# A change to a kernel

A Trainium2 kernel in Tile for eight cores. Each change is traced through the code before it is run; then its result is given, and at the end why.

## The inputs

From the reference program:

~~~python
D_MODEL = 1024
BATCH = 1
SEQ = 256
DEPTH = 1
CHUNK = 64
EPS = 1e-6
GDN_HEADS = 8
GDN_DK = 128
GDN_DV = 128
GDN_QK = GDN_HEADS * GDN_DK
GDN_V = GDN_HEADS * GDN_DV
CONV_W = 4
RWKV_HEAD = 64
RWKV_WIDTH = D_MODEL
RWKV_HEADS = RWKV_WIDTH // RWKV_HEAD
DECAY_LORA = 64
AAA_LORA = 64
GATE_LORA = 128
RWKV_GN_EPS = 64e-5
GDN_QKV_COLS = 2 * GDN_QK + GDN_V
RWKV_COLS = 3 * RWKV_WIDTH + DECAY_LORA + AAA_LORA + GATE_LORA
IN_WIDTHS = (GDN_QKV_COLS, GDN_V, GDN_HEADS, GDN_HEADS, RWKV_COLS, D_MODEL, D_MODEL)
N_IN_COLS = GDN_QKV_COLS + GDN_V + 2 * GDN_HEADS + RWKV_COLS + 2 * D_MODEL
N_EXPERTS = 32
TOP_K = 4
D_FF = D_MODEL
SWIGLU_ALPHA = 1.702
SWIGLU_LIMIT = 7.0
MOE_BLOCK = 128
kernel_name = "hybrid_gdn_rwkv7_moe_block"
~~~

The reference program's inputs, by name, type and shape, before any split over the cores:

~~~text
x: bfloat16 [1, 256, 1024]
norm_mix: bfloat16 [1, 1024]
w_in: bfloat16 [1, 1024, 9488]
gdn_conv: bfloat16 [1, 4, 3072]
gdn_A_log: bfloat16 [1, 8]
gdn_dt_bias: bfloat16 [1, 8]
gdn_norm: bfloat16 [1, 128]
rwkv_mu: bfloat16 [1, 3328]
rwkv_w0: bfloat16 [1, 1024]
rwkv_w2: bfloat16 [1, 64, 1024]
rwkv_a0: bfloat16 [1, 1024]
rwkv_a2: bfloat16 [1, 64, 1024]
rwkv_g2: bfloat16 [1, 128, 1024]
rwkv_k_k: bfloat16 [1, 1024]
rwkv_k_a: bfloat16 [1, 1024]
rwkv_r_k: bfloat16 [1, 16, 64]
rwkv_ln_w: bfloat16 [1, 1024]
rwkv_ln_b: bfloat16 [1, 1024]
proj_a: bfloat16 [1, 1024, 1024]
proj_b: bfloat16 [1, 1024, 1024]
w_out: bfloat16 [1, 1024, 1024]
norm_ffn: bfloat16 [1, 1024]
router_w: bfloat16 [1, 1024, 32]
router_b: bfloat16 [1, 32]
w_gate_up: bfloat16 [1, 32, 1024, 2048]
b_gate_up: bfloat16 [1, 32, 2048]
w_down: bfloat16 [1, 32, 1024, 1024]
b_down: bfloat16 [1, 32, 1024]
norm_final: bfloat16 [1024]
~~~

## The kernel

This version passes the check below. Parts that the changes do not touch are left out, as marked.

~~~python
import numpy as np
import ml_dtypes
from concourse import mybir
import concourse.bass as bass
AF = mybir.ActivationFunctionType
ALU = mybir.AluOpType
AX = mybir.AxisListType
bf = mybir.dt.bfloat16
f32 = mybir.dt.float32
E8 = ("core_a", "core_b", "hbm")
P = 128
LAM = float(np.exp(-0.5))
CAP = 64
GROUP = [list(range(8))]
def input_shard_spec():
    last = (None, E8)
    return {
        "gdn_A_log": last, "gdn_dt_bias": last,
        "rwkv_w0": last, "rwkv_a0": last, "rwkv_k_k": last, "rwkv_k_a": last,
        "rwkv_ln_w": last, "rwkv_ln_b": last,
        "rwkv_r_k": (None, E8, None),
        "rwkv_w2": (None, None, E8), "rwkv_a2": (None, None, E8), "rwkv_g2": (None, None, E8),
# ... lines 23 to 27 left out
def _consts():
    i = np.arange(P)
    ident = np.eye(P)
    blk64 = (i[:, None] // 64 == i[None, :] // 64) * 1.0
# ... lines 32 to 41 left out
    iota = np.tile(np.arange(P)[None, :], (P, 1)) * 1.0
# ... lines 43 to 48 left out
def dbg(name, ap):
    pass
def kernel(tc, ins, outs):
    nc = tc.nc
    V, A, G, PE, SP = nc.vector, nc.scalar, nc.gpsimd, nc.tensor, nc.sync
# ... lines 54 to 67 left out
    ):
        def bank(dtype=f32):
            n = 512 if dtype == f32 else 1024
            return psp.tile([P, n], dtype, tag="ps", name="ps")
        gt = {}
        dt_ = {}
        def load_g(e, pool):
            t = pool.tile([P, 8, 2048], bf, tag=f"g{e}", name=f"g{e}")
            for m in range(8):
                SP.dma_start(out=t[:, :, m * 256:(m + 1) * 256],
                             in_=wg[0, e][:, m * 256:(m + 1) * 256].rearrange("(k p) f -> p k f", p=P))
            gt[e] = t
        def load_d(e, pool, tag):
            t = pool.tile([P, 8, 1024], bf, tag=tag, name=f"d{e}")
            for k in range(0, 8, 2):
                SP.dma_start(out=t[:, k:k + 2, :],
                             in_=wd[0, e][k * P:(k + 2) * P].rearrange("(k p) f -> p k f", p=P))
            dt_[e] = t
        cpb = per.tile([P, 3 * P], bf, name="cpb")
        cpf = per.tile([P, 3 * P], f32, name="cpf")
        identb, triB, onesB = cpb[:, 0:P], cpb[:, P:2 * P], cpb[:, 2 * P:3 * P]
        identf, blk4, iota = cpf[:, 0:P], cpf[:, P:2 * P], cpf[:, 2 * P:3 * P]
        prm = per.tile([P, 64], f32, name="prm")
        bgu = per.tile([P, 2, 32], f32, name="bgu")
        own = per.tile([P, 1], f32, name="own")
        nfin = per.tile([P, 256], bf, name="nfin")
        rbB = per.tile([P, 32], bf, name="rbB")
        bd = per.tile([4, 1024], bf, name="bd")
        eps6 = per.tile([P, 1], f32, name="eps6")
        epsg = per.tile([P, 1], f32, name="epsg")
        qsc = per.tile([P, 1], f32, name="qsc")
        V.memset(eps6[:], 1e-6)
        V.memset(epsg[:], 64e-5)
        V.memset(qsc[:], float(-0.5 * np.log(128.0)))
        xsel = per.tile([P, 8, 4 * CAP], bf, name="xsel")
        SgT = per.tile([P, 2, 2, P], bf, name="SgT")
        GT = per.tile([4, 2, P], bf, name="GT")
        yacc = per.tile([P, 2, 1024], bf, name="yacc")
        mix_cm = tc.sbuf_pool(name="mix", bufs=1)
        mix = mix_cm.__enter__()
        def T(shape, dtype=f32, name="t", tag=None):
            return mix.tile(shape, dtype, name=name, tag=tag or name)
        win = T([P, 8, 1424], bf, "win")
        x_sb = T([P, 2, 1024], bf, "x_sb", "big4a")
        for tt in range(2):
# ... lines 113 to 117 left out
        A.dma_start(out=rows[25:33], in_=ins["norm_mix"][0].rearrange("(r c) -> r c", c=P))
        SP.dma_start(out=rows[0:3], in_=mu[0:3072].rearrange("(r c) -> r c", c=1024)[:, bass.ds(spid * P, P)])
        A.dma_start(out=rows[3:5], in_=mu[3072:3328].rearrange("(r c) -> r c", c=P))
        win_v = ins["w_in"][0].rearrange("(k p) c -> p k c", p=P)
        A.dma_start(out=win[:, :, 0:256], in_=win_v[:, :, 7184:7440])
        for r, nm in ((5, "rwkv_w0"), (6, "rwkv_a0"), (7, "rwkv_k_k"), (8, "rwkv_k_a"), (10, "rwkv_ln_w"),
                      (11, "rwkv_ln_b"), (24, "gdn_norm")):
            A.dma_start(out=rows[r:r + 1], in_=ins[nm][:, :])
        A.dma_start(out=rows[9:10], in_=ins["rwkv_r_k"][0].rearrange("h n -> (h n)").unsqueeze(0))
# ... lines 127 to 129 left out
        A.dma_start(out=rows[33:41], in_=ins["norm_ffn"][0].rearrange("(r c) -> r c", c=P))
# ... lines 131 to 134 left out
        A.dma_start(out=win[:, :, 1408:1424], in_=win_v[:, :, 4096:4112])
        cmb = T([P, 12 * P], bf, "cmb")
        A.dma_start(out=cmb[:], in_=d_mb[:])
        blk64 = cmb[:, 0:P]
# ... lines 139 to 141 left out
        A.dma_start(out=tri_f[:], in_=d_mf[:])
        wa2 = T([P, 2, P], bf, "wa2")
        V.memset(wa2[:], 0.0)
        A.dma_start(out=wa2[0:64, 0], in_=ins["rwkv_w2"][0])
        A.dma_start(out=wa2[64:128, 1], in_=ins["rwkv_a2"][0])
        g2 = T([P, P], bf, "g2")
        A.dma_start(out=g2[:], in_=ins["rwkv_g2"][0])
        alog = T([P, 2], bf, "alog")
        A.dma_start(out=alog[:, 0:1], in_=ins["gdn_A_log"].partition_broadcast(P) if False else ins["gdn_A_log"][0:1, 0:1].to_broadcast([P, 1]))
        A.dma_start(out=alog[:, 1:2], in_=ins["gdn_dt_bias"][0:1, 0:1].to_broadcast([P, 1]))
# ... lines 152 to 164 left out
        for tt in range(2):
# ... lines 166 to 168 left out
        SP.dma_start(out=bgr[:], in_=ins["b_gate_up"][0].rearrange("e (m c) -> (e m) c", c=256))
        load_g(0, wres)
        load_d(0, wres, "d03")
        tp = bank(bf)
        PE.transpose(tp[:, 0:42], rows[:], identb[0:42, 0:42])
        V.tensor_copy(out=prm[:, 0:42], in_=tp[:, 0:42])
        V.tensor_scalar(out=prm[:, 42:47], in0=prm[:, 0:5], scalar1=-1.0, scalar2=1.0, op0=ALU.mult, op1=ALU.add)
        V.tensor_scalar(out=prm[:, 47:49], in0=prm[:, 5:7], scalar1=-1.0, scalar2=None, op0=ALU.mult)
        V.tensor_scalar(out=prm[:, 49:50], in0=prm[:, 8:9], scalar1=-1.0, scalar2=1.0, op0=ALU.mult, op1=ALU.add)
# ... lines 178 to 180 left out
        V.tensor_copy(out=bgu[:].rearrange("p h m -> p (h m)"), in_=tpb[:, 0:64])
        def col(i):
            return prm[:, i:i + 1]
        ss = T([P, 2], f32, "ss")
        junk = T([P, 1024], bf, "junk")
        A.activation(out=junk[:], in_=x_sb[:, 0], func=AF.Square, accum_out=ss[:, 0:1])
        A.activation(out=junk[:], in_=x_sb[:, 1], func=AF.Square, accum_out=ss[:, 1:2])
        rstd = T([P, 2], f32, "rstd")
        A.activation(out=rstd[:], in_=ss[:], func=AF.Ln, scale=1.0 / 1024, bias=eps6[:])
        A.activation(out=rstd[:], in_=rstd[:], func=AF.Exp, scale=-0.5)
        xs = T([P, 2, 1024], bf, "xs", "big4b")
        hT = T([P, 8, 256], bf, "hT", "hT")
        for tt in range(2):
            V.tensor_scalar(out=xs[:, tt], in0=x_sb[:, tt], scalar1=rstd[:, tt:tt + 1], scalar2=None, op0=ALU.mult)
            pst = bank(bf)
            for k in range(8):
                PE.transpose(pst[:, k * P:(k + 1) * P], xs[:, tt, k * P:(k + 1) * P], identb)
            for hh in range(2):
                V.tensor_tensor(out=hT[:, hh * 4:hh * 4 + 4, tt * P:(tt + 1) * P],
                                in0=pst[:, hh * 512:(hh + 1) * 512].rearrange("p (k c) -> p k c", c=P),
                                in1=prm[:, 25 + hh * 4:29 + hh * 4].unsqueeze(2).to_broadcast([P, 4, P]), op=ALU.mult)
        def inproj(c0):
            ps = bank()
            for k in range(8):
                PE.matmul(ps[:, 0:256], win[:, k, c0:c0 + P], hT[:, k, :], start=(k == 0), stop=(k == 7))
            return ps[:, 0:256]
        def sigm(dst, src, bias=None, scale=-1.0, eng=None):
            kw = {} if bias is None else {"bias": bias}
            A.activation(out=dst, in_=src, func=AF.Exp, scale=scale, **kw)
            V.tensor_scalar(out=dst, in0=dst, scalar1=1.0, scalar2=None, op0=ALU.add)
            V.reciprocal(out=dst, in_=dst)
        shA = T([P, 5, 257], f32, "shA")
        V.memset(shA[:, :, 0:1], 0.0)
        def mix_shift(ps, i, dst):
            A.activation(out=shA[:, i, 1:257], in_=ps, func=AF.Copy, scale=col(i))
            V.scalar_tensor_tensor(out=dst, in0=ps, scalar=col(42 + i), in1=shA[:, i, 0:256], op0=ALU.mult, op1=ALU.add)
        ps = inproj(0)
        wa = T([P, 256], f32, "wa")
        mix_shift(ps, 3, wa[:])
        lo = T([P, 256], bf, "lo")
        tw = T([64, 256], f32, "tw")
        sigm(tw[:], wa[0:64], scale=-2.0)
        V.tensor_scalar(out=lo[0:64], in0=tw[:], scalar1=2.0, scalar2=-1.0, op0=ALU.mult, op1=ALU.add)
        V.tensor_copy(out=lo[64:128], in_=wa[64:128])
        ps = inproj(128)
        xg = T([P, 256], f32, "xg")
        mix_shift(ps, 4, xg[:])
        sigm(xg[:], xg[:])
        sxg = T([P, 256], bf, "sxg")
        V.tensor_copy(out=sxg[:], in_=xg[:])
        rkv = []
        for i, nm in enumerate(("rT", "kraw", "vT")):
# ... lines 233 to 236 left out
        rT, kraw, vT = rkv
        ps = bank()
# ... lines 239 to 241 left out
        ps = bank()
        PE.matmul(ps[:, 0:256], wa2[:, 1], lo[:], start=True, stop=True)
        aa = T([P, 256], f32, "aa")
        sigm(aa[:], ps[:, 0:256], bias=col(48))
        ps = bank()
        PE.matmul(ps[:, 0:256], g2[:], sxg[:], start=True, stop=True)
        gg = T([P, 256], f32, "gg")
        A.copy(out=gg[:], in_=ps[:, 0:256])
        onesf = T([P, P], f32, "onesf")
        V.memset(onesf[:], 1.0)
        cs = T([P, 2, 129], f32, "cs")
# ... lines 253 to 255 left out
        bpn = T([P, 6], f32, "bpn")
# ... lines 257 to 260 left out
            V.tensor_scalar(out=bpn[:, 2 + c:3 + c], in0=cs[:, c, 64:65], scalar1=-LAM, scalar2=None, op0=ALU.mult)
            A.activation(out=Ep[:, c], in_=cs[:, c], func=AF.Exp, scale=-LAM, bias=bpn[:, c:c + 1])
            A.activation(out=En[:, c], in_=cs[:, c, 1:129], func=AF.Exp, scale=LAM, bias=bpn[:, 2 + c:3 + c])
        V.tensor_tensor(out=bpn[:, 4:5], in0=cs[:, 0, 64:65], in1=cs[:, 1, 64:65], op=ALU.subtract)
        V.tensor_tensor(out=bpn[:, 5:6], in0=bpn[:, 4:5], in1=cs[:, 0, 128:129], op=ALU.subtract)
        sc1 = T([P, 1], f32, "sc1")
        A.activation(out=sc1[:], in_=bpn[:, 5:6], func=AF.Exp, scale=LAM)
        kkr = T([P, 256], f32, "kkr")
        V.tensor_scalar(out=kkr[:], in0=kraw[:], scalar1=col(7), scalar2=None, op0=ALU.mult)
        sq = T([P, 256], bf, "sq")
        A.activation(out=sq[:], in_=kkr[:], func=AF.Square)
        ps = bank()
        PE.matmul(ps[:, 0:256], blk64, sq[:], start=True, stop=True)
        rs = T([P, 256], f32, "rs")
        A.activation(out=rs[:], in_=ps[:, 0:256], func=AF.Ln, bias=eps6[:])
        A.activation(out=rs[:], in_=rs[:], func=AF.Exp, scale=-0.5)
        V.tensor_tensor(out=kkr[:], in0=kkr[:], in1=rs[:], op=ALU.mult)
        kp = T([P, 256], f32, "kp")
        V.tensor_scalar(out=kp[:], in0=aa[:], scalar1=col(8), scalar2=col(49), op0=ALU.mult, op1=ALU.add)
        V.tensor_tensor(out=kp[:], in0=kp[:], in1=kraw[:], op=ALU.mult)
        V.tensor_tensor(out=aa[:], in0=aa[:], in1=kkr[:], op=ALU.mult)
        ar = T([P, 2, 2, P], bf, "ar")
        bT = T([P, 2, P], bf, "bT")
        kT_ = T([P, 2, P], bf, "kT_")
        def c2(t):
            return t[:].rearrange("p (c t) -> p c t", c=2)
        V.tensor_tensor(out=ar[:, :, 0], in0=c2(kkr), in1=Ep[:, :, 0:128], op=ALU.mult)
        V.tensor_tensor(out=ar[:, :, 1], in0=c2(rT), in1=Ep[:, :, 1:129], op=ALU.mult)
        V.tensor_tensor(out=bT[:], in0=c2(aa), in1=En[:], op=ALU.mult)
        V.tensor_tensor(out=kT_[:], in0=c2(kp), in1=En[:], op=ALU.mult)
        rk = T([P, 256], f32, "rk")
        V.tensor_tensor(out=rk[:], in0=rT[:], in1=kp[:], op=ALU.mult)
        rkb = T([P, 256], bf, "rkb")
        V.tensor_scalar(out=rkb[:], in0=rk[:], scalar1=col(9), scalar2=None, op0=ALU.mult)
        ps = bank()
        PE.matmul(ps[:, 0:256], blk64, rkb[:], start=True, stop=True)
        bon = T([P, 256], f32, "bon")
        V.tensor_tensor(out=bon[:], in0=ps[:, 0:256], in1=vT[:], op=ALU.mult)
        vTb = T([P, 256], bf, "vTb")
        G.tensor_copy(out=vTb[:], in_=vT[:])
        diag = T([P, 12, P], bf, "diag")
        for n in range(12):
            G.tensor_scalar(out=diag[:, n], in0=identb, scalar1=col(12 + n), scalar2=None, op0=ALU.mult)
        pad = T([P, 3, 259], bf, "pad")
        G.memset(pad[:, :, 0:3], 0.0)
        qkv = []
        for n in range(3):
# ... lines 308 to 314 left out
            if n < 2:
# ... lines 316 to 323 left out
                    A.activation(out=rsn[:], in_=rsn[:], func=AF.Exp, scale=-0.5, bias=qsc[:])
                else:
                    A.activation(out=rsn[:], in_=rsn[:], func=AF.Exp, scale=-0.5)
                t = T([P, 2, P], bf, f"qk{n}")
                V.tensor_tensor(out=t[:].rearrange("p c t -> p (c t)"), in0=sg[:], in1=rsn[:], op=ALU.mult)
            else:
                t = T([P, 2, P], bf, "gv")
                V.tensor_tensor(out=t[:].rearrange("p c t -> p (c t)"), in0=sg[:], in1=ps2[:, 0:256], op=ALU.mult)
            qkv.append(t)
        qT, kT, gvT = qkv
        ps = bank()
        for tt in range(2):
# ... lines 336 to 339 left out
        V.tensor_copy(out=ab[:].rearrange("p t c -> p (t c)"), in_=ps[:, 0:32])
        beta = T([P, 2], f32, "beta")
        araw = T([P, 2], f32, "araw")
        V.tensor_copy(out=beta[:], in_=ab[:, :, bass.ds(vpid, 1)].rearrange("p t o -> p (t o)"))
        V.tensor_copy(out=araw[:], in_=ab[:, :, bass.ds(vpid + 8, 1)].rearrange("p t o -> p (t o)"))
        sigm(beta[:], beta[:])
        alf = T([P, 2], f32, "alf")
        V.tensor_copy(out=alf[:], in_=alog[:])
        nA = T([P, 1], f32, "nA")
        A.activation(out=nA[:], in_=alf[:, 0:1], func=AF.Exp)
        V.tensor_scalar(out=araw[:], in0=araw[:], scalar1=alf[:, 1:2], scalar2=None, op0=ALU.add)
        sp_ = T([P, 2], f32, "sp_")
        A.activation(out=sp_[:], in_=araw[:], func=AF.Abs)
        A.activation(out=sp_[:], in_=sp_[:], func=AF.Exp, scale=-1.0)
        A.activation(out=sp_[:], in_=sp_[:], func=AF.Ln, bias=1.0)
        V.scalar_tensor_tensor(out=sp_[:], in0=araw[:], scalar=0.0, in1=sp_[:], op0=ALU.max, op1=ALU.add)
        gl_ = T([P, 2], f32, "gl_")
        V.tensor_scalar(out=gl_[:], in0=sp_[:], scalar1=nA[:], scalar2=-1.0, op0=ALU.mult, op1=ALU.mult)
# ... lines 358 to 364 left out
        V.tensor_copy(out=gc[:], in_=psg[:, 256:258])
        DT = T([P, 2, P], f32, "DT")
        DL = T([P, 2, P], f32, "DL")
# ... lines 368 to 372 left out
        A.activation(out=DT[:], in_=DT[:], func=AF.Exp)
        A.activation(out=DL[:], in_=DL[:], func=AF.Exp, scale=-1.0)
        egr = T([P, P], f32, "egr")
        A.activation(out=egr[:], in_=psg[:, P:2 * P], func=AF.Exp)
        kdc = T([P, 1], f32, "kdc")
        kds = T([P, 1], f32, "kds")
        V.tensor_copy(out=kdc[:], in_=psg[:, 127:128])
        A.activation(out=kds[:], in_=gc[:, 0:1], func=AF.Exp, scale=-1.0, bias=kdc[:])
        kbs = T([P, 1], f32, "kbs")
        A.activation(out=kbs[:], in_=gc[:, 1:2], func=AF.Exp)
        V.tensor_tensor(out=kbs[:], in0=kbs[:], in1=beta[:, 1:2], op=ALU.mult)
        for c in range(2):
            G.tensor_tensor(out=DT[:, c], in0=DT[:, c], in1=rwmask[:, 2 * P:3 * P], op=ALU.mult)
            G.tensor_tensor(out=DL[:, c], in0=DL[:, c], in1=rwmask[:, 0:P], op=ALU.mult)
        qdT = T([P, P], bf, "qdT")
        V.tensor_tensor(out=qdT[:], in0=qT[:, 1], in1=egr[:], op=ALU.mult)
        gates3 = []
        for n in range(3):
# ... lines 391 to 394 left out
                V.tensor_tensor(out=sg[:], in0=sg[:], in1=ps, op=ALU.mult)
            gates3.append(sg)
        sz, sga, sgb = gates3
        Mg = T([P, 2, P], bf, "Mg")
        atT = T([P, 2, P], bf, "atT")
        for c in range(2):
            ps = bank()
            PE.matmul(ps[:, 0:P], kT[:, c], kT[:, c], start=True, stop=True)
            PE.matmul(ps[:, P:2 * P], kT[:, c], qT[:, c], start=True, stop=True)
            V.scalar_tensor_tensor(out=Mg[:, c], in0=ps[:, 0:P], scalar=beta[:, c:c + 1], in1=DL[:, c],
                                   op0=ALU.mult, op1=ALU.mult)
            V.tensor_tensor(out=atT[:, c], in0=ps[:, P:2 * P], in1=DT[:, c], op=ALU.mult)
        RM = T([P, 4, 4, P], bf, "RM")
        for c in range(2):
            for h in range(2):
                s = 2 * c + h
# ... lines 411 to 413 left out
                PE.matmul(ps[:, P:3 * P], kT_[hs_, c], ar[hs_, c].rearrange("p a t -> p (a t)"), start=True, stop=True)
                PE.matmul(ps[:, 3 * P:4 * P], bT[hs_, c], ar[hs_, c, 1], start=True, stop=True)
                V.tensor_tensor(out=RM[:, s].rearrange("p a t -> p (a t)"), in0=ps[:], in1=rwmask, op=ALU.mult)
        ktok0 = T([P, P], bf, "ktok0")
        ktok1 = T([P, P], bf, "ktok1")
        bvt = T([P, 2, P], bf, "bvt")
        ps = bank(bf)
        PE.transpose(ps[:, 0:P], kT[:, 0], identb)
        PE.transpose(ps[:, P:2 * P], kT[:, 1], identb)
        PE.transpose(ps[:, 2 * P:3 * P], gvT[:, 0], identb)
        PE.transpose(ps[:, 3 * P:4 * P], gvT[:, 1], identb)
        V.tensor_scalar(out=ktok0[:], in0=ps[:, 0:P], scalar1=kds[:], scalar2=None, op0=ALU.mult)
        V.tensor_scalar(out=ktok1[:], in0=ps[:, P:2 * P], scalar1=kbs[:], scalar2=None, op0=ALU.mult)
        for c in range(2):
            V.tensor_scalar(out=bvt[:, c], in0=ps[:, (2 + c) * P:(3 + c) * P], scalar1=beta[:, c:c + 1], scalar2=None,
                            op0=ALU.mult)
        rtok = T([P, 5, P], bf, "rtok")
        ps = bank(bf)
        for n, src in enumerate((vTb[:, 0:P], vTb[:, P:2 * P], kT_[:, 0], ar[:, 1, 0], bT[:, 0])):
            PE.transpose(ps[:, n * P:(n + 1) * P], src, identb)
        A.copy(out=rtok[:, 0:4].rearrange("p a t -> p (a t)"), in_=ps[:, 0:512])
        A.activation(out=rtok[:, 4], in_=ps[:, 512:640], func=AF.Copy, scale=-1.0)
        AV = T([P, 4, 64], bf, "AV")
        ps = bank()
        for s in range(4):
            c, h = s // 2, s % 2
            PE.matmul(ps[:, s * 64:(s + 1) * 64], RM[:, s, 1], rtok[:, c, h * 64:(h + 1) * 64], start=True, stop=True)
        A.copy(out=AV[:].rearrange("p s v -> p (s v)"), in_=ps[:, 0:256])
        def solve(Ms, nm):
            n = len(Ms)
            nb = (2 * n + 3) // 4
            X = Y = [identb] * n
            for li in range(7):
                last = li == 6
                mk = lev[:, li * P:(li + 1) * P]
                R = mix.tile([P, n, P], bf, name=f"R{nm}", tag=f"R{nm}", bufs=2)
                ps = bank()
                for s in range(n):
                    PE.matmul(ps[:, s * P:(s + 1) * P], Ms[s], Y[s], start=True, stop=True)
                V.tensor_tensor(out=R[:], in0=ps[:, 0:n * P].rearrange("p (s t) -> p s t", t=P),
                                in1=mk.unsqueeze(1).to_broadcast([P, n, P]), op=ALU.mult)
                XY = mix.tile([P, 2, n, P], bf, name=f"Y{nm}", tag=f"Y{nm}", bufs=2)
                psy = bank()
                for s in range(n):
                    PE.matmul(psy[:, s * P:(s + 1) * P], identb, Y[s], start=True, stop=False)
                    PE.matmul(psy[:, s * P:(s + 1) * P], X[s], R[:, s], start=False, stop=True)
                A.copy(out=XY[:, 0].rearrange("p s t -> p (s t)"), in_=psy[:, 0:n * P])
                if not last:
                    psx = bank()
                    for s in range(n):
                        PE.matmul(psx[:, s * P:(s + 1) * P], identb, X[s], start=True, stop=False)
                        PE.matmul(psx[:, s * P:(s + 1) * P], R[:, s], X[s], start=False, stop=True)
                    V.tensor_copy(out=XY[:, 1].rearrange("p s t -> p (s t)"), in_=psx[:, 0:n * P])
                Y = [XY[:, 0, s] for s in range(n)]
                X = [XY[:, 1, s] for s in range(n)]
            return Y
        YG = solve([Mg[:, 0], Mg[:, 1]], "g")
        YR = solve([RM[:, s, 0] for s in range(4)], "r")
        po = bank()
        ps = bank()
        PE.matmul(ps[:, 0:P], YG[0], bvt[:, 0], start=True, stop=True)
        PE.matmul(ps[:, P:2 * P], ktok1[:], YG[1], start=True, stop=True)
        vn0 = T([P, P], bf, "vn0")
        V.tensor_copy(out=vn0[:], in_=ps[:, 0:P])
        wT = T([P, P], bf, "wT")
        A.activation(out=wT[:], in_=ps[:, P:2 * P], func=AF.Copy, scale=-1.0)
        PE.matmul(po[:, 0:P], atT[:, 0], vn0[:], start=True, stop=True)
        ps = bank()
        PE.matmul(ps[:, 0:P], ktok0[:], vn0[:], start=True, stop=True)
        S1 = T([P, P], bf, "S1")
        V.tensor_copy(out=S1[:], in_=ps[:, 0:P])
        ps = bank()
        PE.matmul(ps[:, 0:P], YG[1], bvt[:, 1], start=True, stop=False)
        PE.matmul(ps[:, 0:P], wT[:], S1[:], start=False, stop=True)
        vn1 = T([P, P], bf, "vn1")
        V.tensor_copy(out=vn1[:], in_=ps[:, 0:P])
        PE.matmul(po[:, P:2 * P], qdT[:], S1[:], start=True, stop=False)
        PE.matmul(po[:, P:2 * P], atT[:, 1], vn1[:], start=False, stop=True)
        ssg = T([P, 2], f32, "ssg")
        for c in range(2):
            A.activation(out=junk[:, 0:P], in_=po[:, c * P:(c + 1) * P], func=AF.Square, accum_out=ssg[:, c:c + 1])
        A.activation(out=ssg[:], in_=ssg[:], func=AF.Ln, scale=1.0 / 128, bias=eps6[:])
        A.activation(out=ssg[:], in_=ssg[:], func=AF.Exp, scale=-0.5)
        on = T([P, 2, P], bf, "on")
        for c in range(2):
            V.tensor_scalar(out=on[:, c], in0=po[:, c * P:(c + 1) * P], scalar1=ssg[:, c:c + 1], scalar2=None, op0=ALU.mult)
        yab = T([P, 2, 256], bf, "yab")
        ps = bank(bf)
        for c in range(2):
            PE.transpose(ps[:, c * P:(c + 1) * P], on[:, c], identb)
        V.scalar_tensor_tensor(out=yab[:, 0], in0=ps[:, 0:256], scalar=col(24), in1=sz[:], op0=ALU.mult, op1=ALU.mult)
        ro = bank()
        ps = bank()
        for h in range(2):
            PE.matmul(ps[:, h * 64:(h + 1) * 64], YR[h], AV[:, h], start=True, stop=True)
        U0 = T([P, P], bf, "U0")
        V.tensor_copy(out=U0[:], in_=ps[:, 0:P])
        for h in range(2):
            hv = slice(h * 64, (h + 1) * 64)
            PE.matmul(ro[:, hv], RM[:, h, 2], rtok[:, 0, hv], start=True, stop=False)
            PE.matmul(ro[:, hv], RM[:, h, 3], U0[:, hv], start=False, stop=True)
        ps = bank()
        PE.matmul(ps[:, 0:P], rtok[:, 2], rtok[:, 0], start=True, stop=False)
        PE.matmul(ps[:, 0:P], rtok[:, 4], U0[:], start=False, stop=True)
        Sbd = T([P, P], bf, "Sbd")
        V.scalar_tensor_tensor(out=Sbd[:], in0=ps[:, 0:P], scalar=sc1[:], in1=blk64, op0=ALU.mult, op1=ALU.mult)
        ps = bank()
        for h in range(2):
            hv = slice(h * 64, (h + 1) * 64)
            PE.matmul(ps[:, h * P:(h + 1) * P], rtok[:, 3], YR[2 + h], start=True, stop=True)
        WT = T([P, P], bf, "WT")
        A.copy(out=WT[0:64], in_=ps[0:64, 0:P])
        A.copy(out=WT[64:128], in_=ps[64:128, P:2 * P])
        ps = bank()
        for h in range(2):
            hv = slice(h * 64, (h + 1) * 64)
            PE.matmul(ps[:, hv], WT[:], Sbd[:, hv], start=True, stop=False)
            PE.matmul(ps[:, hv], YR[2 + h], AV[:, 2 + h], start=False, stop=True)
        U1 = T([P, P], bf, "U1")
        V.tensor_copy(out=U1[:], in_=ps[:, 0:P])
        for h in range(2):
            hv = slice(h * 64, (h + 1) * 64)
            ov = slice(P + h * 64, P + (h + 1) * 64)
            PE.matmul(ro[:, ov], ar[:, 1, 1], Sbd[:, hv], start=True, stop=False)
            PE.matmul(ro[:, ov], RM[:, 2 + h, 2], rtok[:, 1, hv], start=False, stop=False)
            PE.matmul(ro[:, ov], RM[:, 2 + h, 3], U1[:, hv], start=False, stop=True)
        st = T([P, 4, 6], f32, "st")
# ... lines 541 to 544 left out
        rsr = T([P, 4], f32, "rsr")
        A.activation(out=rsr[:], in_=mv[:, :, 1:2].rearrange("p s o -> p (s o)"), func=AF.Ln, bias=epsg[:])
        A.activation(out=rsr[:], in_=rsr[:], func=AF.Exp, scale=-0.5)
        orn = T([P, 4, 64], bf, "orn")
        for s in range(4):
            V.tensor_scalar(out=orn[:, s], in0=ro[:, s * 64:(s + 1) * 64], scalar1=mv[:, s, 0:1], scalar2=rsr[:, s:s + 1],
                            op0=ALU.subtract, op1=ALU.mult)
        ps = bank(bf)
        for c in range(2):
            PE.transpose(ps[:, c * P:(c + 1) * P], orn[:, 2 * c:2 * c + 2].rearrange("p s v -> p (s v)"), identb)
        yb = T([P, 256], f32, "yb")
        V.tensor_scalar(out=yb[:], in0=ps[:, 0:256], scalar1=col(10), scalar2=col(11), op0=ALU.mult, op1=ALU.add)
        V.tensor_tensor(out=yb[:], in0=yb[:], in1=bon[:], op=ALU.add)
        V.tensor_tensor(out=yab[:, 1], in0=yb[:], in1=gg[:], op=ALU.mult)
        dbg("yab", yab[:].rearrange("p a t -> p (a t)"))
        def bcast(dst, src, pat, sem_sets):
            pass
        yall = T([P, 8, 2, 256], bf, "yall")
        with tc.collective(replica_groups=GROUP, shared_outs=[yall[:]], sems=1) as cc:
            (recv,) = cc.sems
            inc = cc.remote_dma_broadcast_einops(yall[:].rearrange("p r a t -> p r (a t)"), yab[:].rearrange("p a t -> p (a t)"),
# ... lines 566 to 570 left out
            for k in range(8):
                PE.matmul(ps[:, 0:256], wpa[:, a, k], yall[:, k, a], start=(k == 0), stop=(k == 7))
            V.tensor_tensor(out=mgt[:, a], in0=ps[:, 0:256], in1=gsb[:], op=ALU.mult)
        mT = T([P, 256], bf, "mT")
        V.tensor_tensor(out=mT[:], in0=mgt[:, 0], in1=mgt[:, 1], op=ALU.add)
        dbg("mT", mT[:])
        mall = T([P, 8, 256], bf, "mall", "hT")
        with tc.collective(replica_groups=GROUP, shared_outs=[mall[:]], sems=1) as cc:
            (recv,) = cc.sems
            inc = cc.remote_dma_broadcast_einops(mall[:], mT[:], remote_sem=recv, repeat="R p f -> S p R f")
            cc.wait_inc(recv, inc, acquire=[mall[:]])
        x2 = T([P, 2, P], f32, "x2")
        ps = bank()
        for tt in range(2):
            for k in range(8):
                PE.matmul(ps[:, tt * P:(tt + 1) * P], mall[:, k, tt * P:(tt + 1) * P], wo[:, k], start=(k == 0), stop=(k == 7))
        V.tensor_tensor(out=x2[:].rearrange("p t c -> p (t c)"), in0=ps[:, 0:256], in1=xown[:].rearrange("p t c -> p (t c)"), op=ALU.add)
        x2b = T([P, 2, P], bf, "x2b")
        V.tensor_copy(out=x2b[:], in_=x2[:])
        lg = T([P, 2, 33], f32, "lg")
        for tt in range(2):
            A.activation(out=junk[:, 0:P], in_=x2[:, tt], func=AF.Square, accum_out=lg[:, tt, 32:33])
        rwf = T([P, 32], f32, "rwf")
        V.tensor_scalar(out=rwf[:], in0=rwb[:], scalar1=col(41), scalar2=None, op0=ALU.mult)
        ps = bank()
        for tt in range(2):
            PE.transpose(ps[:, tt * P:(tt + 1) * P], x2[:, tt], identf)
        x2T = T([P, 256], f32, "x2T")
        A.copy(out=x2T[:], in_=ps[:, 0:256])
        ps = bank()
        for tt in range(2):
            PE.matmul(ps[:, tt * 32:(tt + 1) * 32], x2T[:, tt * P:(tt + 1) * P], rwf[:], start=True, stop=True)
        V.tensor_copy(out=lg[:, :, 0:32], in_=ps[:, 0:64].rearrange("p (t c) -> p t c", t=2))
# ... lines 604 to 614 left out
        V.tensor_reduce(out=ls[:], in_=lgall[:].rearrange("p r c -> p c r"), axis=AX.X, op=ALU.add)
        lsv = ls[:].rearrange("p (t c) -> p t c", t=2)
        r2 = T([P, 2], f32, "r2")
        A.activation(out=r2[:], in_=lsv[:, :, 32:33].rearrange("p t o -> p (t o)"), func=AF.Ln, scale=1.0 / 1024, bias=eps6[:])
        A.activation(out=r2[:], in_=r2[:], func=AF.Exp, scale=-0.5)
# ... lines 620 to 627 left out
        for tt in range(2):
# ... lines 629 to 637 left out
        V.reciprocal(out=sm[:], in_=sm[:])
        for tt in range(2):
# ... lines 640 to 643 left out
        V.tensor_copy(out=gml[:].rearrange("p t a e -> p (t a) e"), in_=gm[:].rearrange("p t a e -> p (t a) e")[:, :, bass.ds(vpid * 4, 4)])
# ... lines 645 to 653 left out
        S = T([P, 2, 4, CAP], bf, "S")
# ... lines 655 to 687 left out
        ):
# ... lines 689 to 695 left out
            yE = mp.tile([P, 2, 1024], bf, name="yE")
            for e in range(4):
# ... lines 698 to 703 left out
                t1 = mp.tile([P, 8, CAP], f32, name="t1")
                t2 = mp.tile([P, 8, CAP], f32, name="t2")
                sg = mp.tile([P, 8, CAP], f32, name="sg")
                a = mp.tile([P, 8, CAP], bf, name="act", tag=f"act{e % 2}")
# ... lines 708 to 728 left out
            ybuf = mp.tile([P, 8, 256], bf, name="ybuf")
# ... lines 730 to 738 left out
            z = mp.tile([P, 8, 256], bf, name="z", tag="yE")
# ... lines 740 to 746 left out
            fj = mp.tile([P, 256], f32, name="fj", tag="t1")
            fs = mp.tile([P, 2], f32, name="fs")
# ... lines 749 to 753 left out
            fo = mp.tile([P, 256], bf, name="fo")
            V.scalar_tensor_tensor(out=fo[:], in0=ps[:, 0:256], scalar=fs[:, 1:2], in1=nfin[:], op0=ALU.mult, op1=ALU.mult)
            fall = mp.tile([P, 8, 256], bf, name="fall", tag="ybuf")
# ... lines 757 to 765 left out
~~~

## The check

Each version is built for the chip and then run in the instruction-level simulator with its race detector on. The run must end, and the outputs must be finite and agree with the reference within bounds. A version can fail by a data race, a semaphore race, a deadlock, NaN or inf, wrong values, a read of memory that it has not written, or a refusal by the build. The simulator fills memory that was never written with NaN and refuses most reads of bytes that still belong to an earlier tile. Tile gives a tile its slot at its first write; tiles of one tag take their slots in the order in which the code first writes them, while other ready work may be reordered; a deadlock over slots is found when the kernel is built.

## Change 1, to the kernel above

~~~diff
--- before.py
+++ after.py
@@ -7,6 +7,7 @@
 AX = mybir.AxisListType
 bf = mybir.dt.bfloat16
 f32 = mybir.dt.float32
+f16 = mybir.dt.float16
 E8 = ("core_a", "core_b", "hbm")
 P = 128
 LAM = float(np.exp(-0.5))
@@ -93,9 +94,11 @@
         nfin = per.tile([P, 256], bf, name="nfin")
         rbB = per.tile([P, 32], bf, name="rbB")
         bd = per.tile([4, 1024], bf, name="bd")
+        ident16 = per.tile([P, P], f16, name="ident16")
         eps6 = per.tile([P, 1], f32, name="eps6")
         epsg = per.tile([P, 1], f32, name="epsg")
         qsc = per.tile([P, 1], f32, name="qsc")
+        G.tensor_copy(out=ident16[:], in_=identb)
         V.memset(eps6[:], 1e-6)
         V.memset(epsg[:], 64e-5)
         V.memset(qsc[:], float(-0.5 * np.log(128.0)))
@@ -181,24 +184,25 @@
         V.tensor_copy(out=bgu[:].rearrange("p h m -> p (h m)"), in_=tpb[:, 0:64])
         def col(i):
             return prm[:, i:i + 1]
-        ss = T([P, 2], f32, "ss")
         junk = T([P, 1024], bf, "junk")
-        A.activation(out=junk[:], in_=x_sb[:, 0], func=AF.Square, accum_out=ss[:, 0:1])
-        A.activation(out=junk[:], in_=x_sb[:, 1], func=AF.Square, accum_out=ss[:, 1:2])
-        rstd = T([P, 2], f32, "rstd")
-        A.activation(out=rstd[:], in_=ss[:], func=AF.Ln, scale=1.0 / 1024, bias=eps6[:])
-        A.activation(out=rstd[:], in_=rstd[:], func=AF.Exp, scale=-0.5)
-        xs = T([P, 2, 1024], bf, "xs", "big4b")
-        hT = T([P, 8, 256], bf, "hT", "hT")
-        for tt in range(2):
-            V.tensor_scalar(out=xs[:, tt], in0=x_sb[:, tt], scalar1=rstd[:, tt:tt + 1], scalar2=None, op0=ALU.mult)
-            pst = bank(bf)
+        hT = T([P, 8, 256], f16, "hT", "hT")
+        xq = T([P, 8, 256], bf, "xq", "big4b")
+        pssq = bank()
+        pstt = [bank(bf), bank(bf)]
+        for tt in range(2):
             for k in range(8):
-                PE.transpose(pst[:, k * P:(k + 1) * P], xs[:, tt, k * P:(k + 1) * P], identb)
-            for hh in range(2):
-                V.tensor_tensor(out=hT[:, hh * 4:hh * 4 + 4, tt * P:(tt + 1) * P],
-                                in0=pst[:, hh * 512:(hh + 1) * 512].rearrange("p (k c) -> p k c", c=P),
-                                in1=prm[:, 25 + hh * 4:29 + hh * 4].unsqueeze(2).to_broadcast([P, 4, P]), op=ALU.mult)
+                PE.transpose(pstt[tt][:, k * P:(k + 1) * P], x_sb[:, tt, k * P:(k + 1) * P], identb)
+            A.activation(out=xq[:, :, tt * P:(tt + 1) * P], in_=pstt[tt][:].rearrange("p (k c) -> p k c", c=P), func=AF.Square)
+        for k in range(8):
+            PE.matmul(pssq[:, 0:256], onesB, xq[:, k], start=(k == 0), stop=(k == 7))
+        rstdB = T([P, 256], f32, "rstdB")
+        A.activation(out=rstdB[:], in_=pssq[:, 0:256], func=AF.Ln, scale=1.0 / 1024, bias=eps6[:])
+        A.activation(out=rstdB[:], in_=rstdB[:], func=AF.Exp, scale=-0.5)
+        for k in range(8):
+            for tt in range(2):
+                V.scalar_tensor_tensor(out=hT[:, k, tt * P:(tt + 1) * P], in0=pstt[tt][:, k * P:(k + 1) * P],
+                                       scalar=prm[:, 25 + k:26 + k], in1=rstdB[:, tt * P:(tt + 1) * P],
+                                       op0=ALU.mult, op1=ALU.mult)
         def inproj(c0):
             ps = bank()
             for k in range(8):
@@ -217,7 +221,7 @@
         ps = inproj(0)
         wa = T([P, 256], f32, "wa")
         mix_shift(ps, 3, wa[:])
-        lo = T([P, 256], bf, "lo")
+        lo = T([P, 256], f16, "lo")
         tw = T([64, 256], f32, "tw")
         sigm(tw[:], wa[0:64], scale=-2.0)
         V.tensor_scalar(out=lo[0:64], in0=tw[:], scalar1=2.0, scalar2=-1.0, op0=ALU.mult, op1=ALU.add)
@@ -226,7 +230,7 @@
         xg = T([P, 256], f32, "xg")
         mix_shift(ps, 4, xg[:])
         sigm(xg[:], xg[:])
-        sxg = T([P, 256], bf, "sxg")
+        sxg = T([P, 256], f16, "sxg")
         V.tensor_copy(out=sxg[:], in_=xg[:])
         rkv = []
         for i, nm in enumerate(("rT", "kraw", "vT")):
@@ -261,10 +265,11 @@
             V.tensor_scalar(out=bpn[:, 2 + c:3 + c], in0=cs[:, c, 64:65], scalar1=-LAM, scalar2=None, op0=ALU.mult)
             A.activation(out=Ep[:, c], in_=cs[:, c], func=AF.Exp, scale=-LAM, bias=bpn[:, c:c + 1])
             A.activation(out=En[:, c], in_=cs[:, c, 1:129], func=AF.Exp, scale=LAM, bias=bpn[:, 2 + c:3 + c])
-        V.tensor_tensor(out=bpn[:, 4:5], in0=cs[:, 0, 64:65], in1=cs[:, 1, 64:65], op=ALU.subtract)
-        V.tensor_tensor(out=bpn[:, 5:6], in0=bpn[:, 4:5], in1=cs[:, 0, 128:129], op=ALU.subtract)
-        sc1 = T([P, 1], f32, "sc1")
-        A.activation(out=sc1[:], in_=bpn[:, 5:6], func=AF.Exp, scale=LAM)
+        tdk = T([P, P], f32, "tdk")
+        V.tensor_scalar(out=bpn[:, 4:5], in0=cs[:, 0, 128:129], scalar1=-LAM, scalar2=None, op0=ALU.mult)
+        A.activation(out=tdk[:], in_=cs[:, 0, 1:129], func=AF.Exp, scale=LAM, bias=bpn[:, 4:5])
+        tda = T([P, 129], f32, "tda")
+        A.activation(out=tda[:], in_=cs[:, 1], func=AF.Exp, scale=-LAM)
         kkr = T([P, 256], f32, "kkr")
         V.tensor_scalar(out=kkr[:], in0=kraw[:], scalar1=col(7), scalar2=None, op0=ALU.mult)
         sq = T([P, 256], bf, "sq")
@@ -279,29 +284,34 @@
         V.tensor_scalar(out=kp[:], in0=aa[:], scalar1=col(8), scalar2=col(49), op0=ALU.mult, op1=ALU.add)
         V.tensor_tensor(out=kp[:], in0=kp[:], in1=kraw[:], op=ALU.mult)
         V.tensor_tensor(out=aa[:], in0=aa[:], in1=kkr[:], op=ALU.mult)
-        ar = T([P, 2, 2, P], bf, "ar")
-        bT = T([P, 2, P], bf, "bT")
-        kT_ = T([P, 2, P], bf, "kT_")
+        ar = T([P, 2, 2, P], f32, "ar")
+        bT = T([P, 2, P], f32, "bT")
+        kT_ = T([P, 2, P], f32, "kT_")
         def c2(t):
             return t[:].rearrange("p (c t) -> p c t", c=2)
         V.tensor_tensor(out=ar[:, :, 0], in0=c2(kkr), in1=Ep[:, :, 0:128], op=ALU.mult)
         V.tensor_tensor(out=ar[:, :, 1], in0=c2(rT), in1=Ep[:, :, 1:129], op=ALU.mult)
         V.tensor_tensor(out=bT[:], in0=c2(aa), in1=En[:], op=ALU.mult)
         V.tensor_tensor(out=kT_[:], in0=c2(kp), in1=En[:], op=ALU.mult)
+        dec = T([P, 4, P], f16, "dec")
+        G.tensor_tensor(out=dec[:, 0], in0=kp[:, 0:P], in1=tdk[:], op=ALU.mult)
+        G.tensor_tensor(out=dec[:, 1], in0=aa[:, 0:P], in1=tdk[:], op=ALU.mult)
+        G.tensor_tensor(out=dec[:, 2], in0=kkr[:, P:2 * P], in1=tda[:, 0:128], op=ALU.mult)
+        G.tensor_tensor(out=dec[:, 3], in0=rT[:, P:2 * P], in1=tda[:, 1:129], op=ALU.mult)
         rk = T([P, 256], f32, "rk")
         V.tensor_tensor(out=rk[:], in0=rT[:], in1=kp[:], op=ALU.mult)
-        rkb = T([P, 256], bf, "rkb")
+        rkb = T([P, 256], f16, "rkb")
         V.tensor_scalar(out=rkb[:], in0=rk[:], scalar1=col(9), scalar2=None, op0=ALU.mult)
         ps = bank()
         PE.matmul(ps[:, 0:256], blk64, rkb[:], start=True, stop=True)
         bon = T([P, 256], f32, "bon")
         V.tensor_tensor(out=bon[:], in0=ps[:, 0:256], in1=vT[:], op=ALU.mult)
-        vTb = T([P, 256], bf, "vTb")
+        vTb = T([P, 256], f16, "vTb")
         G.tensor_copy(out=vTb[:], in_=vT[:])
         diag = T([P, 12, P], bf, "diag")
         for n in range(12):
             G.tensor_scalar(out=diag[:, n], in0=identb, scalar1=col(12 + n), scalar2=None, op0=ALU.mult)
-        pad = T([P, 3, 259], bf, "pad")
+        pad = T([P, 3, 259], f16, "pad")
         G.memset(pad[:, :, 0:3], 0.0)
         qkv = []
         for n in range(3):
@@ -324,10 +334,10 @@
                     A.activation(out=rsn[:], in_=rsn[:], func=AF.Exp, scale=-0.5, bias=qsc[:])
                 else:
                     A.activation(out=rsn[:], in_=rsn[:], func=AF.Exp, scale=-0.5)
-                t = T([P, 2, P], bf, f"qk{n}")
+                t = T([P, 2, P], f16, f"qk{n}")
                 V.tensor_tensor(out=t[:].rearrange("p c t -> p (c t)"), in0=sg[:], in1=rsn[:], op=ALU.mult)
             else:
-                t = T([P, 2, P], bf, "gv")
+                t = T([P, 2, P], f16, "gv")
                 V.tensor_tensor(out=t[:].rearrange("p c t -> p (c t)"), in0=sg[:], in1=ps2[:, 0:256], op=ALU.mult)
             qkv.append(t)
         qT, kT, gvT = qkv
@@ -384,7 +394,7 @@
         for c in range(2):
             G.tensor_tensor(out=DT[:, c], in0=DT[:, c], in1=rwmask[:, 2 * P:3 * P], op=ALU.mult)
             G.tensor_tensor(out=DL[:, c], in0=DL[:, c], in1=rwmask[:, 0:P], op=ALU.mult)
-        qdT = T([P, P], bf, "qdT")
+        qdT = T([P, P], f16, "qdT")
         V.tensor_tensor(out=qdT[:], in0=qT[:, 1], in1=egr[:], op=ALU.mult)
         gates3 = []
         for n in range(3):
@@ -395,8 +405,8 @@
                 V.tensor_tensor(out=sg[:], in0=sg[:], in1=ps, op=ALU.mult)
             gates3.append(sg)
         sz, sga, sgb = gates3
-        Mg = T([P, 2, P], bf, "Mg")
-        atT = T([P, 2, P], bf, "atT")
+        Mg = T([P, 2, P], f16, "Mg")
+        atT = T([P, 2, P], f16, "atT")
         for c in range(2):
             ps = bank()
             PE.matmul(ps[:, 0:P], kT[:, c], kT[:, c], start=True, stop=True)
@@ -404,7 +414,7 @@
             V.scalar_tensor_tensor(out=Mg[:, c], in0=ps[:, 0:P], scalar=beta[:, c:c + 1], in1=DL[:, c],
                                    op0=ALU.mult, op1=ALU.mult)
             V.tensor_tensor(out=atT[:, c], in0=ps[:, P:2 * P], in1=DT[:, c], op=ALU.mult)
-        RM = T([P, 4, 4, P], bf, "RM")
+        RM = T([P, 4, 4, P], f16, "RM")
         for c in range(2):
             for h in range(2):
                 s = 2 * c + h
@@ -414,26 +424,26 @@
                 PE.matmul(ps[:, P:3 * P], kT_[hs_, c], ar[hs_, c].rearrange("p a t -> p (a t)"), start=True, stop=True)
                 PE.matmul(ps[:, 3 * P:4 * P], bT[hs_, c], ar[hs_, c, 1], start=True, stop=True)
                 V.tensor_tensor(out=RM[:, s].rearrange("p a t -> p (a t)"), in0=ps[:], in1=rwmask, op=ALU.mult)
-        ktok0 = T([P, P], bf, "ktok0")
-        ktok1 = T([P, P], bf, "ktok1")
-        bvt = T([P, 2, P], bf, "bvt")
-        ps = bank(bf)
-        PE.transpose(ps[:, 0:P], kT[:, 0], identb)
-        PE.transpose(ps[:, P:2 * P], kT[:, 1], identb)
-        PE.transpose(ps[:, 2 * P:3 * P], gvT[:, 0], identb)
-        PE.transpose(ps[:, 3 * P:4 * P], gvT[:, 1], identb)
+        ktok0 = T([P, P], f16, "ktok0")
+        ktok1 = T([P, P], f16, "ktok1")
+        bvt = T([P, 2, P], f16, "bvt")
+        ps = bank(f16)
+        PE.transpose(ps[:, 0:P], kT[:, 0], ident16[:])
+        PE.transpose(ps[:, P:2 * P], kT[:, 1], ident16[:])
+        PE.transpose(ps[:, 2 * P:3 * P], gvT[:, 0], ident16[:])
+        PE.transpose(ps[:, 3 * P:4 * P], gvT[:, 1], ident16[:])
         V.tensor_scalar(out=ktok0[:], in0=ps[:, 0:P], scalar1=kds[:], scalar2=None, op0=ALU.mult)
         V.tensor_scalar(out=ktok1[:], in0=ps[:, P:2 * P], scalar1=kbs[:], scalar2=None, op0=ALU.mult)
         for c in range(2):
             V.tensor_scalar(out=bvt[:, c], in0=ps[:, (2 + c) * P:(3 + c) * P], scalar1=beta[:, c:c + 1], scalar2=None,
                             op0=ALU.mult)
-        rtok = T([P, 5, P], bf, "rtok")
-        ps = bank(bf)
-        for n, src in enumerate((vTb[:, 0:P], vTb[:, P:2 * P], kT_[:, 0], ar[:, 1, 0], bT[:, 0])):
-            PE.transpose(ps[:, n * P:(n + 1) * P], src, identb)
+        rtok = T([P, 5, P], f16, "rtok")
+        ps = bank(f16)
+        for n, src in enumerate((vTb[:, 0:P], vTb[:, P:2 * P], dec[:, 0], dec[:, 2], dec[:, 1])):
+            PE.transpose(ps[:, n * P:(n + 1) * P], src, ident16[:])
         A.copy(out=rtok[:, 0:4].rearrange("p a t -> p (a t)"), in_=ps[:, 0:512])
         A.activation(out=rtok[:, 4], in_=ps[:, 512:640], func=AF.Copy, scale=-1.0)
-        AV = T([P, 4, 64], bf, "AV")
+        AV = T([P, 4, 64], f16, "AV")
         ps = bank()
         for s in range(4):
             c, h = s // 2, s % 2
@@ -442,17 +452,17 @@
         def solve(Ms, nm):
             n = len(Ms)
             nb = (2 * n + 3) // 4
-            X = Y = [identb] * n
+            X = Y = [ident16[:]] * n
             for li in range(7):
                 last = li == 6
                 mk = lev[:, li * P:(li + 1) * P]
-                R = mix.tile([P, n, P], bf, name=f"R{nm}", tag=f"R{nm}", bufs=2)
+                R = mix.tile([P, n, P], f16, name=f"R{nm}", tag=f"R{nm}", bufs=2)
                 ps = bank()
                 for s in range(n):
                     PE.matmul(ps[:, s * P:(s + 1) * P], Ms[s], Y[s], start=True, stop=True)
                 V.tensor_tensor(out=R[:], in0=ps[:, 0:n * P].rearrange("p (s t) -> p s t", t=P),
                                 in1=mk.unsqueeze(1).to_broadcast([P, n, P]), op=ALU.mult)
-                XY = mix.tile([P, 2, n, P], bf, name=f"Y{nm}", tag=f"Y{nm}", bufs=2)
+                XY = mix.tile([P, 2, n, P], f16, name=f"Y{nm}", tag=f"Y{nm}", bufs=2)
                 psy = bank()
                 for s in range(n):
                     PE.matmul(psy[:, s * P:(s + 1) * P], identb, Y[s], start=True, stop=False)
@@ -473,19 +483,19 @@
         ps = bank()
         PE.matmul(ps[:, 0:P], YG[0], bvt[:, 0], start=True, stop=True)
         PE.matmul(ps[:, P:2 * P], ktok1[:], YG[1], start=True, stop=True)
-        vn0 = T([P, P], bf, "vn0")
+        vn0 = T([P, P], f16, "vn0")
         V.tensor_copy(out=vn0[:], in_=ps[:, 0:P])
-        wT = T([P, P], bf, "wT")
+        wT = T([P, P], f16, "wT")
         A.activation(out=wT[:], in_=ps[:, P:2 * P], func=AF.Copy, scale=-1.0)
         PE.matmul(po[:, 0:P], atT[:, 0], vn0[:], start=True, stop=True)
         ps = bank()
         PE.matmul(ps[:, 0:P], ktok0[:], vn0[:], start=True, stop=True)
-        S1 = T([P, P], bf, "S1")
+        S1 = T([P, P], f16, "S1")
         V.tensor_copy(out=S1[:], in_=ps[:, 0:P])
         ps = bank()
         PE.matmul(ps[:, 0:P], YG[1], bvt[:, 1], start=True, stop=False)
         PE.matmul(ps[:, 0:P], wT[:], S1[:], start=False, stop=True)
-        vn1 = T([P, P], bf, "vn1")
+        vn1 = T([P, P], f16, "vn1")
         V.tensor_copy(out=vn1[:], in_=ps[:, 0:P])
         PE.matmul(po[:, P:2 * P], qdT[:], S1[:], start=True, stop=False)
         PE.matmul(po[:, P:2 * P], atT[:, 1], vn1[:], start=False, stop=True)
@@ -494,19 +504,19 @@
             A.activation(out=junk[:, 0:P], in_=po[:, c * P:(c + 1) * P], func=AF.Square, accum_out=ssg[:, c:c + 1])
         A.activation(out=ssg[:], in_=ssg[:], func=AF.Ln, scale=1.0 / 128, bias=eps6[:])
         A.activation(out=ssg[:], in_=ssg[:], func=AF.Exp, scale=-0.5)
-        on = T([P, 2, P], bf, "on")
+        on = T([P, 2, P], f16, "on")
         for c in range(2):
             V.tensor_scalar(out=on[:, c], in0=po[:, c * P:(c + 1) * P], scalar1=ssg[:, c:c + 1], scalar2=None, op0=ALU.mult)
-        yab = T([P, 2, 256], bf, "yab")
-        ps = bank(bf)
-        for c in range(2):
-            PE.transpose(ps[:, c * P:(c + 1) * P], on[:, c], identb)
+        yab = T([P, 2, 256], f16, "yab")
+        ps = bank(f16)
+        for c in range(2):
+            PE.transpose(ps[:, c * P:(c + 1) * P], on[:, c], ident16[:])
         V.scalar_tensor_tensor(out=yab[:, 0], in0=ps[:, 0:256], scalar=col(24), in1=sz[:], op0=ALU.mult, op1=ALU.mult)
         ro = bank()
         ps = bank()
         for h in range(2):
             PE.matmul(ps[:, h * 64:(h + 1) * 64], YR[h], AV[:, h], start=True, stop=True)
-        U0 = T([P, P], bf, "U0")
+        U0 = T([P, P], f16, "U0")
         V.tensor_copy(out=U0[:], in_=ps[:, 0:P])
         for h in range(2):
             hv = slice(h * 64, (h + 1) * 64)
@@ -515,13 +525,13 @@
         ps = bank()
         PE.matmul(ps[:, 0:P], rtok[:, 2], rtok[:, 0], start=True, stop=False)
         PE.matmul(ps[:, 0:P], rtok[:, 4], U0[:], start=False, stop=True)
-        Sbd = T([P, P], bf, "Sbd")
-        V.scalar_tensor_tensor(out=Sbd[:], in0=ps[:, 0:P], scalar=sc1[:], in1=blk64, op0=ALU.mult, op1=ALU.mult)
+        Sbd = T([P, P], f16, "Sbd")
+        V.tensor_tensor(out=Sbd[:], in0=ps[:, 0:P], in1=blk64, op=ALU.mult)
         ps = bank()
         for h in range(2):
             hv = slice(h * 64, (h + 1) * 64)
             PE.matmul(ps[:, h * P:(h + 1) * P], rtok[:, 3], YR[2 + h], start=True, stop=True)
-        WT = T([P, P], bf, "WT")
+        WT = T([P, P], f16, "WT")
         A.copy(out=WT[0:64], in_=ps[0:64, 0:P])
         A.copy(out=WT[64:128], in_=ps[64:128, P:2 * P])
         ps = bank()
@@ -529,12 +539,12 @@
             hv = slice(h * 64, (h + 1) * 64)
             PE.matmul(ps[:, hv], WT[:], Sbd[:, hv], start=True, stop=False)
             PE.matmul(ps[:, hv], YR[2 + h], AV[:, 2 + h], start=False, stop=True)
-        U1 = T([P, P], bf, "U1")
+        U1 = T([P, P], f16, "U1")
         V.tensor_copy(out=U1[:], in_=ps[:, 0:P])
         for h in range(2):
             hv = slice(h * 64, (h + 1) * 64)
             ov = slice(P + h * 64, P + (h + 1) * 64)
-            PE.matmul(ro[:, ov], ar[:, 1, 1], Sbd[:, hv], start=True, stop=False)
+            PE.matmul(ro[:, ov], dec[:, 3], Sbd[:, hv], start=True, stop=False)
             PE.matmul(ro[:, ov], RM[:, 2 + h, 2], rtok[:, 1, hv], start=False, stop=False)
             PE.matmul(ro[:, ov], RM[:, 2 + h, 3], U1[:, hv], start=False, stop=True)
         st = T([P, 4, 6], f32, "st")
@@ -545,13 +555,13 @@
         rsr = T([P, 4], f32, "rsr")
         A.activation(out=rsr[:], in_=mv[:, :, 1:2].rearrange("p s o -> p (s o)"), func=AF.Ln, bias=epsg[:])
         A.activation(out=rsr[:], in_=rsr[:], func=AF.Exp, scale=-0.5)
-        orn = T([P, 4, 64], bf, "orn")
+        orn = T([P, 4, 64], f16, "orn")
         for s in range(4):
             V.tensor_scalar(out=orn[:, s], in0=ro[:, s * 64:(s + 1) * 64], scalar1=mv[:, s, 0:1], scalar2=rsr[:, s:s + 1],
                             op0=ALU.subtract, op1=ALU.mult)
-        ps = bank(bf)
-        for c in range(2):
-            PE.transpose(ps[:, c * P:(c + 1) * P], orn[:, 2 * c:2 * c + 2].rearrange("p s v -> p (s v)"), identb)
+        ps = bank(f16)
+        for c in range(2):
+            PE.transpose(ps[:, c * P:(c + 1) * P], orn[:, 2 * c:2 * c + 2].rearrange("p s v -> p (s v)"), ident16[:])
         yb = T([P, 256], f32, "yb")
         V.tensor_scalar(out=yb[:], in0=ps[:, 0:256], scalar1=col(10), scalar2=col(11), op0=ALU.mult, op1=ALU.add)
         V.tensor_tensor(out=yb[:], in0=yb[:], in1=bon[:], op=ALU.add)
@@ -559,7 +569,7 @@
         dbg("yab", yab[:].rearrange("p a t -> p (a t)"))
         def bcast(dst, src, pat, sem_sets):
             pass
-        yall = T([P, 8, 2, 256], bf, "yall")
+        yall = T([P, 8, 2, 256], f16, "yall")
         with tc.collective(replica_groups=GROUP, shared_outs=[yall[:]], sems=1) as cc:
             (recv,) = cc.sems
             inc = cc.remote_dma_broadcast_einops(yall[:].rearrange("p r a t -> p r (a t)"), yab[:].rearrange("p a t -> p (a t)"),
@@ -571,10 +581,10 @@
             for k in range(8):
                 PE.matmul(ps[:, 0:256], wpa[:, a, k], yall[:, k, a], start=(k == 0), stop=(k == 7))
             V.tensor_tensor(out=mgt[:, a], in0=ps[:, 0:256], in1=gsb[:], op=ALU.mult)
-        mT = T([P, 256], bf, "mT")
+        mT = T([P, 256], f16, "mT")
         V.tensor_tensor(out=mT[:], in0=mgt[:, 0], in1=mgt[:, 1], op=ALU.add)
         dbg("mT", mT[:])
-        mall = T([P, 8, 256], bf, "mall", "hT")
+        mall = T([P, 8, 256], f16, "mall", "hT")
         with tc.collective(replica_groups=GROUP, shared_outs=[mall[:]], sems=1) as cc:
             (recv,) = cc.sems
             inc = cc.remote_dma_broadcast_einops(mall[:], mT[:], remote_sem=recv, repeat="R p f -> S p R f")
~~~

### Trace

1. Hunks in order.
- `f16` name added.
- `ident16` tile `[P, P]` f16 in pool `per` (256 B per partition), filled by `G.tensor_copy(out=ident16[:], in_=identb)` before the three memsets.
- Norm rewritten: `ss`, `rstd`, `xs` removed; `xq` takes tag `big4b`, `hT` becomes f16, new banks `pssq` and `pstt[0..1]`, new `rstdB`.
- `lo`, `sxg` to f16.
- `sc1` removed, `tdk` and `tda` added, column 4 of `bpn` rewritten.
- `ar`, `bT`, `kT_` to f32; `dec [P,4,P]` f16 on gpsimd; `rkb`, `vTb`, `pad` to f16.
- `qk{n}`, `gv`, `qdT`, `Mg`, `atT`, `RM` to f16.
- Token-major transposes go to `bank(f16)` with `ident16`; `rtok` takes `dec` sources; `AV` f16.
- `solve`: start value `ident16`, `R` and `XY` f16.
- Chunk tail, `Sbd` without `sc1`, `dec[:, 3]` in place of `ar[:, 1, 1]`, `orn`, `yab`, `yall`, `mT`, `mall` to f16.

2. The new copy's operands. Both sides are SBUF, `[128, 128]`, bf16 in and f16 out, on gpsimd. Nothing touches PSUM, so the engine and memory are legal. The source is `identb`, defined as `cpb[:, 0:P]`.

3. Who writes `cpb` before that read? `cpb = per.tile([P, 3 * P], bf, name="cpb")` creates the tile. The lines following it are `cpf`, the two alias lines (`identb, triB, onesB = ...` and `identf, blk4, iota = ...`), `prm`, `bgu`, `own`, `nfin`, `rbB`, `bd`, `ident16`, `eps6`, `epsg`, `qsc`, and then the copy. None of these is a DMA or an engine write.

4. Could an unseen line sit in that span? A line count settles it. `):` closes at line 68; `bank` is 69 to 71, `gt` 72, `dt_` 73, `load_g` 74 to 79, `load_d` 80 to 85, `cpb` 86, and `nfin` 93. The hunk header `@@ -93,9 +94,11 @@` starts at `nfin`, which agrees. So nothing is omitted between the creation of `cpb` and the copy. The omitted lines 54 to 67 precede the creation of the name and cannot write this tile.

5. Where is `cpb` filled, then? The first later uses are `PE.transpose(tp[:, 0:42], rows[:], identb[0:42, 0:42])` and the rest of the norm. Its load must lie in an omitted range at or after line 113 (113 to 117, 127 to 129, 131 to 134, 152 to 164 are candidates). Every one of them is after the copy in the code.

6. Can the scheduler repair the order? Dependencies are recorded as instructions are traced. At the copy, `cpb` has no writer, so no read-after-write edge exists. The later DMA into `cpb` meets an earlier reader, which gives a write-after-read edge: the load waits for the copy. Reordering therefore cannot put the load first; the edge enforces the wrong order. The copy reads bytes of `cpb` that no instruction has written, on every schedule. The tile gets its slot only at its first write, which is also still ahead.

7. Is the read harmless? `ident16` is written nowhere else. It feeds `PE.transpose(ps[:, 0:P], kT[:, 0], ident16[:])` and `X = Y = [ident16[:]] * n`. The unwritten contents are NaN in the simulator, so if the read itself were let through, NaN would reach every solve. The unwritten read is earlier than that consequence.

8. Norm block. Transposes write `pstt[0]` and `pstt[1]` (8 x 128 bf16 = 2048 B, one bank each), from bf16 `x_sb` with bf16 `identb`. `xq[:, :, 0:128]`, then `[128:256]`, receive squares, and the matmuls at k=0, 3 and 7 add `onesB` times `xq[:, k]` into `pssq[:, 0:256]`, started at 0 and stopped at 7. Each column holds that token's sum of squares on all partitions. `hT` at k=0 uses `prm[:, 25:26]` and at k=7 `prm[:, 32:33]`, the range filled by `rows[25:33]`. `pssq` is requested first but written after both transposes; slots follow writes, and three banks are open together. The bank count of tag `ps` is in omitted lines, but `solve` and `po`/`ps` already hold several; nothing printed shows a cycle.

9. PSUM reads. `V.scalar_tensor_tensor` reads `pstt` from PSUM and `rstdB` from SBUF, so only one tensor input is from PSUM, the limit that the Trainium skill's PSUM page gives. `V.tensor_tensor(out=Sbd[:], in0=ps[:, 0:P], in1=blk64, ...)` has the same form.

10. Decay algebra. The old `sc1` was exp(LAM*(cs0[64] - cs1[64] - cs0[128])), joining the two midpoint references. Now `tdk` is exp(LAM*(cs0[t] - cs0[128])), referenced to the end of chunk 0, and `tda` is exp(-LAM*cs1[t]), referenced to the start of chunk 1. The factor becomes one. Slot by slot: `dec[:, 0]` replaces `kT_[:, 0]`, `dec[:, 2]` replaces `ar[:, 1, 0]` with `tda[:, 0:128]`, `dec[:, 1]` replaces `bT[:, 0]`, and `dec[:, 3]` replaces `ar[:, 1, 1]` with `tda[:, 1:129]`. The forms match. With cs nondecreasing, as the old scalings imply, both exponentials are at most 1, which suits f16.

11. Dtype pairs. `kT_` with `ar` and `bT` with `ar` are f32 on both sides in the printed matmuls; lines 411 to 413 are omitted. Transposes through `bank(f16)` have f16 source, identity and output. `PE.matmul(..., identb, Y[s], ...)` mixes bf16 with f16, as do `win` with `hT` and `blk64` with `rkb`. Both are 2-byte floats; the Trainium skill does not say whether such a pair is refused. This remains a possible second fault with no printed line behind it.

12. Removed names. `sc1` has its only printed reader replaced; `xs`, `ss` and `rstd` have no printed reader left. Collectives keep their shapes and byte sizes: `yall` and `yab` are both f16, as are `mall` and `mT`.

13. Weighing. The copy of `identb` ahead of any write to `cpb` is certain on every schedule and is among the first instructions. The mixed 2-byte pairs rank below it as only possible, and NaN in the solves would be a consequence. The forecast is a failure on a read of memory that was never written, at `G.tensor_copy(out=ident16[:], in_=identb)`.

Verdict before the run: it reads memory that it has not written, or goes out of bounds (chance of passing: 3 in 100).

### Result

The version read memory that it had not written, or went out of bounds.

~~~text
concourse.bass_interp.WorkerFailure: Worker process crashed during simulation: 1 (exit code 1), 2 (exit code 1), 3 (exit code 1), 4 (exit code 1), 5 (exit code 1), 6 (exit code 1), 7 (exit code 1), 8 (exit code 1)
Worker 1 raised RuntimeError: Attempt to read data for sbuf tensor cpb_108 (id: 6) accessed memory that's uninitialized
(The other workers' errors are in this exception's `raised`, and on stderr.)
~~~

## Trying a fix

Steps 3 to 6 found this fault: the uninitialized tensor cpb_108 that Worker 1 names is `cpb`, which the early `ident16` copy reads through `identb`. The repair must place that copy after the load; the first printed transpose with `identb` is a point known to follow it.

~~~diff
--- before.py
+++ after.py
@@ -99,5 +99,4 @@
         epsg = per.tile([P, 1], f32, name="epsg")
         qsc = per.tile([P, 1], f32, name="qsc")
-        G.tensor_copy(out=ident16[:], in_=identb)
         V.memset(eps6[:], 1e-6)
         V.memset(epsg[:], 64e-5)
@@ -175,4 +174,5 @@
         tp = bank(bf)
         PE.transpose(tp[:, 0:42], rows[:], identb[0:42, 0:42])
+        G.tensor_copy(out=ident16[:], in_=identb)
         V.tensor_copy(out=prm[:, 0:42], in_=tp[:, 0:42])
         V.tensor_scalar(out=prm[:, 42:47], in0=prm[:, 0:5], scalar1=-1.0, scalar2=1.0, op0=ALU.mult, op1=ALU.add)
~~~

The copy now reads `identb` where the passing kernel already reads it, so it waits for the load, and every reader of `ident16` comes later. No tile or byte is added. The remaining risk is a second fault hidden so far: bf16 operands paired with float16 in matmuls, the three open banks of the norm, or float16 values in the solves. The build got through and the decay algebra balances, so a pass is likely. Chance of passing: 86 in 100.

The patched version passed the check.

The run confirms that the moved copy reads written bytes and that no second fault shows under the check; the patched version was not run on a chip. The patch cures the fault, keeps the whole change and adds only the wait that the copy needs. It gives up only the copy's early place. The load itself stands in left-out lines, so its exact place stays unseen; a spot directly before `tp = bank(bf)` would likely serve as well.

## Why change 1 failed

The deciding rule comes from the code order and the message: a read traced before a tile's first write is not ordered after it. Before the change, every printed use of `identb` came at the transpose into `tp` or later, which protected these lines.

A chip would be harmed too: `ident16` would hold converted leftover SBUF bytes, and it is the transpose identity and the start value of `solve`. Not run.

The trace in hindsight. The forecast was right. Step 3 decided it by listing everything between `cpb` and the copy, step 4 closed the gap with a line count, and step 6 explained why scheduling cannot help. These three steps hold.

Step 5 placed the load in left-out lines; only its being later mattered, and the message confirms that the bytes were unwritten at the read. Step 8 left the bank count open and step 11 the omitted matmuls and the bf16 with f16 pairs, such as `identb` with `Y[s]`. The patched version keeps all of these lines, so the check accepts them. The algebra of step 10 is likewise kept and agrees with the reference within bounds.

To carry over. When a change to a Tile kernel adds a read of a tile, under its own name or through an alias such as `identb`, find the traced lines that write the bytes it reads and check that the new read stands after them. Tile orders a read only after writes already traced.
